# Two transformer blocks with modulated norms, latent attention, retention and feed-forward

A Trainium2 kernel in Tile, and a series of changes to it. Each change is traced through the code, then its result is given.

The kernel carries 256 tokens of width 1024 in two 128-row tiles, `xr`, through two blocks of mixing, attention and feed-forward. Each projection weight block is loaded into a `raw` tile and split into high and low float32r halves; a product then takes three matmuls, issued by `mm3` or inline, that accumulate in PSUM banks tagged `acc`, `tr` and `at`. The Scalar and Vector engines evacuate PSUM and do norms, rotary terms and softmax, while GpSimd does small power steps and memsets. Tiles come from tagged pools with fixed slot counts, and Tile derives the waits from each tile's reads and writes, so slot lifetimes decide whether the program can proceed. Most modulation vectors from `w_ada` are accumulated by `ada_tick` between projection units, and `drive` interleaves two token halves with a lag of six units so that both use the same split weights.

## The inputs

The reference program's inputs, by name, type and shape:

~~~text
x: float32 [1, 256, 1024]
c: float32 [1, 1024]
ctx: float32 [1, 256, 1024]
c_ctx: float32 [1024]
w_ada: float32 [1, 1024, 6144]
b_ada: float32 [1, 6144]
g_norm1: float32 [1, 1024]
w_in: float32 [1, 1024, 2592]
g_q: float32 [1, 256]
w_uq: float32 [1, 256, 768]
g_kv: float32 [1, 256]
w_ukv: float32 [1, 256, 1024]
ret_decay: float32 [1, 2, 4]
g_ret: float32 [1, 512]
w_out: float32 [1, 1024, 1024]
g_norm2: float32 [1, 1024]
w_up: float32 [1, 1024, 5632]
conv_w: float32 [1, 3, 5632]
conv_b: float32 [1, 5632]
w_down: float32 [1, 2816, 1024]
g_final: float32 [1024]
mem_2: float32 [1, 256, 1024]
w_in_2: float32 [1, 1024, 2816]
sinks_2: float32 [1, 8]
hgrn_lb_2: float32 [2, 512]
hgrn_onorm_2: float32 [1, 128]
w_out_2: float32 [1, 1024, 1024]
g_mix_pre_2: float32 [1, 1024]
g_mix_post_2: float32 [1, 1024]
g_mem_2: float32 [1, 1024]
g_x_pre_2: float32 [1, 1024]
g_x_post_2: float32 [1, 1024]
wq_x_2: float32 [1, 1024, 1024]
wk_x_2: float32 [1, 1024, 1024]
wv_x_2: float32 [1, 1024, 1024]
wo_x_2: float32 [1, 1024, 1024]
g_ffn_pre_2: float32 [1, 1024]
g_ffn_post_2: float32 [1, 1024]
w_gate_2: float32 [1, 1024, 2816]
w_up_2: float32 [1, 1024, 2816]
w_down_2: float32 [1, 2816, 1024]
~~~

## The kernel

This version passes the check below. Parts that the changes do not touch are left out, as marked.

~~~python
import math
from contextlib import ExitStack
import numpy as np
import concourse.bass as bass
import concourse.tile as tile
from concourse import mybir
F32 = mybir.dt.float32
F32R = mybir.dt.float32r
BF16 = mybir.dt.bfloat16
U32 = mybir.dt.uint32
AF = mybir.ActivationFunctionType
ALU = mybir.AluOpType
AX = mybir.AxisListType
PSUM = bass.MemoryType.PSUM
P = 128
T = 256
D = 1024
KD = D // P
FF = 2816
KF = FF // P
EPS = 1e-6
LAG = 6
FM_COLS = {}
# ... lines 24 to 29 left out
NFM = _o
ROW_COLS = {}
# ... lines 32 to 36 left out
NROW = _o
CST = {}
# ... lines 39 to 51 left out
def body(tc, A, out):
    nc = tc.nc
    es = ExitStack()
    with es:
        _body(nc, tc, A, out, es)
def _body(nc, tc, A, out, es):
    pool = lambda name, bufs=1, **kw: es.enter_context(tc.tile_pool(name=name, bufs=bufs, **kw))
    cp = pool("cp")
    ps = pool("ps", space=PSUM)
    sm = pool("sm", bufs=3)
    per = pool("per")
    def acc_tile():
        return ps.tile([P, 512], F32, tag="acc", name="acc", bufs=4)
    def tr_tile():
        return ps.tile([P, 512], F32, tag="tr", name="tr", bufs=2)
    def at_tile():
        return ps.tile([P, 512], F32, tag="at", name="at", bufs=2)
    def small(w=1, tag="sm", bufs=None):
        kw = {} if bufs is None else {"bufs": bufs}
        return sm.tile([P, w], F32, tag=f"{tag}{w}", name=f"{tag}{w}", **kw)
    fm = cp.tile([P, NFM], F32, name="fm")
    nc.sync.dma_start(fm, A["fm"])
    FM = lambda n, i=None: (fm[:, FM_COLS[n][0]:FM_COLS[n][1]] if i is None
                            else fm[:, FM_COLS[n][0] + i:FM_COLS[n][0] + i + 1])
    def bc_row(dst, name, a=0, b=None):
        o, e = ROW_COLS[name]
        e = e if b is None else o + b
        o = o + a
        nc.sync.dma_start(dst, A["rows"][0:1, o:e].broadcast_to([P, e - o]))
    mhalf = cp.tile([P, 8], F32, name="mhalf")
    nc.vector.memset(mhalf, -0.5)
    ones = cp.tile([P, P], F32, name="ones")
    nc.vector.memset(ones, 1.0)
    ident = cp.tile([P, P], F32, name="ident")
    nc.sync.dma_start(ident, A["cst1"][:, 0:128])
    junk = cp.tile([P, 512], BF16, name="junk")
    def finish_rstd(ss, n, w=1, mul=None):
        r = small(w, "rs")
        nc.gpsimd.tensor_scalar(out=r, in0=ss, scalar1=1.0 / n, scalar2=EPS, op0=ALU.mult, op1=ALU.add)
        nc.gpsimd.tensor_tensor(out=r, in0=r, in1=mhalf[:, 0:w], op=ALU.pow)
        return r
    def rms(parts, n):
        parts = [p[:, i:min(i + 512, p.shape[-1])] for p in parts for i in range(0, p.shape[-1], 512)]
        ss = small(len(parts), "ss")
        for i, a in enumerate(parts):
            w = a.shape[-1]
            nc.scalar.activation(junk[:, 0:w], a, AF.Square, accum_out=ss[:, i:i + 1])
        if len(parts) > 1:
            s1 = small(1, "ss")
            nc.vector.tensor_tensor(out=s1, in0=ss[:, 0:1], in1=ss[:, 1:2], op=ALU.add)
            ss = s1
        return finish_rstd(ss, n)
    def split_from(h, l, src):
        nc.scalar.copy(h, src)
        nc.vector.tensor_tensor(out=l, in0=src, in1=h.bitcast(F32), op=ALU.subtract)
    def transpose_split(src, dh, dl, nblk):
        for b in range(0, nblk, 4):
            m = min(4, nblk - b)
            t = tr_tile()
            for j in range(m):
                nc.tensor.transpose(t[:, j * P:(j + 1) * P], src[:, (b + j) * P:(b + j + 1) * P], ident)
            tv = t[:, 0:m * P].rearrange("p (j n) -> p j n", j=m)
            split_from(dh[:, b:b + m, :], dl[:, b:b + m, :], tv)
    class Xt:
        def __init__(self, pl, tag, nk, n, bufs):
            self.h = pl.tile([P, nk, n], F32R, tag=tag + "h", name=tag + "h", bufs=bufs)
            self.l = pl.tile([P, nk, n], F32R, tag=tag + "l", name=tag + "l", bufs=bufs)
        def half(self, t):
            return self.h[:, :, t * P:(t + 1) * P], self.l[:, :, t * P:(t + 1) * P]
    def mm3(accs, xh, xl, wh, wl, first, last):
        for i, a in enumerate(accs):
            nc.tensor.matmul(a, lhsT=xh, rhs=wh[i], start=first, stop=False)
        for i, a in enumerate(accs):
            nc.tensor.matmul(a, lhsT=xh, rhs=wl[i], start=False, stop=False)
        for i, a in enumerate(accs):
            nc.tensor.matmul(a, lhsT=xl, rhs=wh[i], start=False, stop=last)
    class Weights:
        def __init__(self, pl, nraw, nsplit):
            self.base, self.nraw, self.nsplit = pl, nraw, nsplit
            self.ext, self.next, self.n = None, 0, 0
        def extend(self, pl, nsplit):
            self.ext, self.next, self.n = pl, nsplit, 0
        def raw(self):
            return self.base.tile([P, 1024], F32, tag="raw", name="raw", bufs=self.nraw)
        def pair(self):
            n = self.n
            self.n += 1
            late = self.ext is not None and (n // self.next) % 2
            pl, tag, bufs = (self.ext, "x", self.next) if late else (self.base, "w", self.nsplit)
            return [pl.tile([P, 1024], F32R, tag=tag + c, name=tag + c, bufs=bufs) for c in "hl"]
        def unit(self, ap, nk, width, gains=None):
            n = nk * width
            raw = self.raw()
            wh, wl = self.pair()
            if nk == 1:
                nc.sync.dma_start(raw[:, 0:n], ap)
            else:
                nc.sync.dma_start(raw[:, 0:n].rearrange("p (k n) -> p k n", k=nk),
                                  ap.rearrange("(k p) n -> p k n", p=P))
            if gains is None:
                nc.scalar.copy(wh[:, 0:n], raw[:, 0:n])
                nc.vector.tensor_tensor(out=wl[:, 0:n], in0=raw[:, 0:n], in1=wh[:, 0:n].bitcast(F32),
                                        op=ALU.subtract)
            else:
                for k in range(nk):
                    s = slice(k * width, (k + 1) * width)
                    nc.scalar.activation(wh[:, s], raw[:, s], AF.Copy, scale=gains[k])
                    nc.vector.scalar_tensor_tensor(out=wl[:, s], in0=raw[:, s], scalar=gains[k],
                                                   in1=wh[:, s].bitcast(F32), op0=ALU.mult,
                                                   op1=ALU.subtract)
            return wh, wl
    class Unit:
        def __init__(self, W, ap, ks, width, gain=None):
            self.W, self.ap, self.ks, self.width, self.gain = W, ap, ks, width, gain
            self.t = None
        def get(self):
            if self.t is None:
                g = None if self.gain is None else [FM(self.gain, k) for k in self.ks]
                self.t = self.W().unit(self.ap, len(self.ks), self.width, g)
            return self.t
    def units_for(W, w, c0, width, K, gain=None):
        nk = max(1, min(K, 1024 // width))
        res = []
        for k in range(0, K, nk):
            res.append(Unit(W, w[k * P:(k + nk) * P, c0:c0 + width], list(range(k, k + nk)), width, gain))
        return res
    def gemm_unit(accs, xs, u, K):
        wh, wl = u.get()
        for j, k in enumerate(u.ks):
            o = j * u.width
            step = u.width if u.width <= 512 else 512
            whs = [wh[:, o + i:o + i + step] for i in range(0, u.width, step)]
            wls = [wl[:, o + i:o + i + step] for i in range(0, u.width, step)]
            mm3(accs, xs[0][:, k, :], xs[1][:, k, :], whs, wls, k == 0, k == K - 1)
    xr = [per.tile([P, D], F32, name=f"xr{t}") for t in range(2)]
    KV = lambda shape, dt=F32: per.tile(list(shape), dt, tag="kv", name="kv", bufs=4)
    kTm = [KV((P, 4, T)) for _ in range(2)]
    vm = [KV((P, D)) for _ in range(2)]
    A2 = per.tile([P, 8], F32, name="A2")
    B2 = per.tile([P, 8], F32, name="B2")
    XT = lambda: Xt(per, "xT", 8, T, 2)
    bct = lambda: per.tile([P, D], F32, tag="bc", name="bc", bufs=2)
    WP = Weights(pool("wp"), 5, 4)
    W = lambda: WP
    silc = cp.tile([P, 8, 2], F32, name="silc")
    nc.scalar.activation(silc.rearrange("p k s -> p s k"), fm[:, 0:16].rearrange("p (s k) -> p s k", s=2), AF.Silu)
    with ExitStack() as e1:
        p1 = lambda name, bufs=1: e1.enter_context(tc.tile_pool(name=name, bufs=bufs))
        s = p1("s1")
        S8 = lambda shape=(P, 8, T), dt=F32: s.tile(list(shape), dt, tag="s8", name="s8", bufs=4)
        S4 = lambda shape=(P, 1024), dt=F32: s.tile(list(shape), dt, tag="s4", name="s4", bufs=9)
        S2 = lambda shape=(P, 512), dt=F32: s.tile(list(shape), dt, tag="s2", name="s2", bufs=5)
        S1 = lambda shape=(P, 256), dt=F32: s.tile(list(shape), dt, tag="s1k", name="s1k", bufs=3)
        c1 = s.tile([P, NC1 - 128], F32, name="c1")
        C1 = lambda n: c1[:, CST[n][0] - 128:CST[n][1] - 128]
        memr = []
        for t in range(2):
            m = S4()
            nc.sync.dma_start(m, A["mem"][t * P:(t + 1) * P, :])
            memr.append(m)
        memT_h = S8(dt=F32R)
        memT_l = S8(dt=F32R)
        for t in range(2):
            r = rms([memr[t]], D)
            mn = S4()
            nc.scalar.activation(mn, memr[t], AF.Copy, scale=r)
            transpose_split(mn, memT_h[:, :, t * P:(t + 1) * P], memT_l[:, :, t * P:(t + 1) * P], 8)
        def ada_acc(g, eng=None):
            a = S4()
            nc.gpsimd.memset(a, 0.0)
            o = ROW_COLS["b_ada"][0] + g * 1024
            nc.sync.dma_start(a[0:1, :], A["rows"][0:1, o:o + 1024])
            return a
        def ada_unit(g, k, accs):
            raw = W().raw()
            nc.sync.dma_start(raw, A["w_ada"][k * P:(k + 1) * P, g * 1024:(g + 1) * 1024])
            for a, off in accs:
                nc.vector.scalar_tensor_tensor(out=a, in0=raw, scalar=silc[:, k, off:off + 1], in1=a,
                                               op0=ALU.mult, op1=ALU.add)
        def ada_fm(acc, dst):
            for b in range(0, 8, 4):
                t = tr_tile()
                for j in range(4):
                    nc.tensor.matmul(t[:, j:j + 1], lhsT=acc[:, (b + j) * P:(b + j + 1) * P], rhs=ones[:, 0:1],
                                     start=True, stop=True)
                nc.vector.tensor_copy(dst[:, b:b + 4], t[:, 0:4])
        def ada_bc(acc, dst):
            for i in range(2):
                t = tr_tile()
                nc.tensor.matmul(t, lhsT=ones, rhs=acc[:, i * 512:(i + 1) * 512], start=True, stop=True)
                nc.scalar.copy(dst[:, i * 512:(i + 1) * 512], t)
        def scale_gain(dst, sc, gname):
            nc.vector.scalar_tensor_tensor(out=dst, in0=sc, scalar=1.0, in1=FM(gname), op0=ALU.add, op1=ALU.mult)
        acc0 = [ada_acc(0), ada_acc(0)]
        mem_steps = []
        for g in range(2):
            st = {}
            def k_step(u, i, g=g, st=st):
                if i == 0:
                    st["acc"] = [acc_tile(), acc_tile()]
                wh, wl = u.get()
                for j, k in enumerate(u.ks):
                    for wt, xt, fl in ((wh, memT_h, 0), (wh, memT_l, 1), (wl, memT_h, 2)):
                        for b in range(4):
                            nc.tensor.matmul(st["acc"][b // 2][:, (b % 2) * T:(b % 2 + 1) * T],
# ... lines 257 to 267 left out
            def v_step(u, i, g=g, st=st):
                if i == 0:
                    st["acc"] = [acc_tile(), acc_tile()]
                for t in range(2):
                    sl = slice(t * P, (t + 1) * P)
                    gemm_unit([st["acc"][t]], (memT_h[:, :, sl], memT_l[:, :, sl]), u, 8)
                    if i == 3:
                        nc.scalar.copy(vm[t][:, g * 512:(g + 1) * 512], st["acc"][t])
# ... lines 276 to 278 left out
        cnT = S8()
        def norm_T(src, dst, t):
            r = rms([src], D)
            n = S4()
            nc.scalar.activation(n, src, AF.Copy, scale=r)
            for b in range(0, 8, 4):
                tt = tr_tile()
                for j in range(4):
                    nc.tensor.transpose(tt[:, j * P:(j + 1) * P], n[:, (b + j) * P:(b + j + 1) * P], ident)
                nc.scalar.copy(dst[:, b:b + 4, t * P:(t + 1) * P], tt.rearrange("p (j n) -> p j n", j=4))
        sc_ps = [at_tile() for _ in range(2)]
        def ada_pe(k):
            raw = W().raw()
            nc.sync.dma_start(raw, A["w_ada"][k * P:(k + 1) * P, 1024:2048])
            for i in range(2):
                nc.tensor.matmul(sc_ps[i][0:2, :], lhsT=silc[:, k, :], rhs=raw[:, i * 512:(i + 1) * 512],
                                 start=k == 0, stop=k == 7)
        n_mem = 0
        for i in range(16):
# ... lines 298 to 318 left out
            if i == 9:
                for t in range(2):
                    norm_T(ctxr[t], cnT, t)
        scr = S4((2, 1024))
        for i in range(2):
            nc.scalar.copy(scr[:, i * 512:(i + 1) * 512], sc_ps[i][0:2, :])
        sct = tr_tile()
        for k in range(8):
            nc.tensor.transpose(sct[:, 2 * k:2 * k + 2], scr[:, k * P:(k + 1) * P], ident[0:2, 0:2])
        sc1 = small(16, "sc1", 1)
        for i in range(2):
            nc.vector.tensor_tensor(out=sc1[:, i * 8:i * 8 + 8], in0=sct[:, 0:16].rearrange("p (k s) -> p k s", s=2)[:, :, i],
                                    in1=FM("b_sc1"), op=ALU.add)
        def mod_split(xnT, acc_sh, sc, nm):
            sh = small(8, "mod" + nm, 1)
            ada_fm(acc_sh, sh)
            scale_gain(sc, sc, "g_norm1")
            X = XT()
            for k in range(8):
                if k % 2:
                    nc.scalar.activation(xnT[:, k, :], xnT[:, k, :], AF.Identity, scale=sc[:, k:k + 1],
                                         bias=sh[:, k:k + 1])
                else:
                    nc.vector.tensor_scalar(out=xnT[:, k, :], in0=xnT[:, k, :], scalar1=sc[:, k:k + 1],
                                            scalar2=sh[:, k:k + 1], op0=ALU.mult, op1=ALU.add)
                if k % 4 == 3:
                    q = slice(k - 3, k + 1)
                    split_from(X.h[:, q, :], X.l[:, q, :], xnT[:, q, :])
            return X
        hx = mod_split(xnT, acc0[0], sc1[:, 0:8], "x")
        for i in range(10, 16):
            mem_steps[i]()
        rdec = cp.tile([P, 8], F32, name="rdec")
        bc_row(rdec, "ret_decay")
        lg = cp.tile([P, 8], F32, name="lg")
        nc.scalar.activation(lg, rdec, AF.Exp)
        nc.vector.tensor_scalar(out=lg, in0=lg, scalar1=-1.0, scalar2=None, op0=ALU.mult)
        wst = cp.tile([P, 2, 2, 4], F32, name="wst")
        for d in range(2):
            for jc in range(2):
                nc.vector.tensor_scalar(out=wst[:, d, jc, :], in0=lg[:, d * 4:d * 4 + 4],
                                        scalar1=C1("wexp")[:, d * 2 + jc:d * 2 + jc + 1], scalar2=None, op0=ALU.mult)
        nc.scalar.activation(wst, wst, AF.Exp)
        rqT = S4((P, 4, T))
        rkT = S4((P, 4, T))
        vx = S4((P, 2, 512))
        vc = S4((P, 2, 512))
        kcf = S4((P, 2, 512))
        kcb = S4((P, 2, 512))
        ada_queue = [(g, k) for g in (2, 4, 3, 5) for k in range(8)]
        ada_cur = {}
        gt1 = bct()
        gt2 = bct()
        def ada_tick(n=1):
            for _ in range(n):
                if not ada_queue:
                    return
                g, k = ada_queue.pop(0)
                if k == 0:
                    ada_cur[g] = ada_acc(g)
                ada_unit(g, k, [(ada_cur[g], 0)])
                if k == 7:
                    a = ada_cur[g]
                    if g == 2:
                        ada_bc(a, gt1)
                    elif g == 5:
                        ada_bc(a, gt2)
                    elif g == 3:
                        ada_fm(a, B2)
                    else:
                        ada_fm(a, A2)
                        scale_gain(A2, A2, "g_norm2")
        def proj(c0, width, toks, ticks=(1, 0), mid=None):
            us = units_for(W, A["w_in"], c0, width, 8)
            accs = [[acc_tile()] for _ in toks]
            for i, u in enumerate(us):
                for a, xs in zip(accs, toks):
                    gemm_unit([a[0][:, 0:width]], xs, u, 8)
                ada_tick(ticks[i % 2])
                if i == 1 and mid is not None:
                    mid()
            return [a[0] for a in accs]
        TX = [hx.half(0), hx.half(1)]
        hc = []
        def ret_rope(acc, t, dstT):
            t1 = S2()
            t2 = S2()
            av = acc.rearrange("p (h s n) -> p h s n", h=4, s=2)
            t1v = t1.rearrange("p (h s n) -> p (h s) n", h=4, s=2)
            t2v = t2.rearrange("p (h s n) -> p h s n", h=4, s=2)
            cosb = C1("rcos")[:, t * 64:(t + 1) * 64].unsqueeze(1).broadcast_to([P, 8, 64])
            nc.vector.tensor_tensor(out=t1v, in0=acc.rearrange("p (h n) -> p h n", h=8), in1=cosb, op=ALU.mult)
            for sd in range(2):
                sn = C1("rsin")[:, t * 128 + sd * 64:t * 128 + (sd + 1) * 64].unsqueeze(1).broadcast_to([P, 4, 64])
                nc.vector.tensor_tensor(out=t2v[:, :, sd, :], in0=av[:, :, 1 - sd, :], in1=sn, op=ALU.mult)
            nc.vector.tensor_tensor(out=t1, in0=t1, in1=t2, op=ALU.add)
            tt = tr_tile()
            for h in range(4):
                nc.tensor.transpose(tt[:, h * P:(h + 1) * P], t1[:, h * P:(h + 1) * P], ident)
            nc.scalar.copy(dstT[:, :, t * P:(t + 1) * P], tt.rearrange("p (h n) -> p h n", h=4))
        accs = proj(544, 512, TX, mid=lambda: hc.append(mod_split(cnT, acc0[1], sc1[:, 8:16], "c")))
        TC = [hc[0].half(0), hc[0].half(1)]
        for t in range(2):
            ret_rope(accs[t], t, rqT)
        us = units_for(W, A["w_in"], 0, 544, 8)
        aq = [acc_tile() for _ in range(2)]
        akv = [acc_tile() for _ in range(2)]
        akc = [at_tile() for _ in range(2)]
        for u in us:
            wh, wl = u.get()
            k = u.ks[0]
            for t in range(2):
                xh, xl = TX[t][0][:, k, :], TX[t][1][:, k, :]
                mm3([aq[t][:, 0:256], akv[t][:, 0:288]], xh, xl, [wh[:, 0:256], wh[:, 256:544]],
                    [wl[:, 0:256], wl[:, 256:544]], k == 0, k == 7)
            for t in range(2):
                xh, xl = TC[t][0][:, k, :], TC[t][1][:, k, :]
                mm3([akc[t][:, 0:288]], xh, xl, [wh[:, 256:544]], [wl[:, 256:544]], k == 0, k == 7)
            ada_tick()
        cqT_h = S2((P, 2, T), F32R)
# ... lines 439 to 442 left out
        kpe = s.tile([P, 4, 32], F32, name="kpe")
        for t in range(2):
# ... lines 445 to 452 left out
            transpose_split(cq, cqT_h[:, :, t * P:(t + 1) * P], cqT_l[:, :, t * P:(t + 1) * P], 2)
        def rope32(dst, src, t, nh):
            cb = C1("mcos")[:, t * 32:(t + 1) * 32]
            sb = C1("msin")[:, t * 32:(t + 1) * 32]
            t1 = S1((P, nh, 32))
            t2 = S1((P, nh, 2, 2, 8))
            nc.vector.tensor_tensor(out=t1, in0=src, in1=cb.unsqueeze(1).broadcast_to([P, nh, 32]), op=ALU.mult)
            sv = src.rearrange("p h (r s e) -> p h r s e", r=2, s=2)
            sn = sb.rearrange("p (r s e) -> p r s e", r=2, s=2)
            for sd in range(2):
                nc.vector.tensor_tensor(out=t2[:, :, :, sd, :], in0=sv[:, :, :, 1 - sd, :],
                                        in1=sn[:, :, sd, :].unsqueeze(1).broadcast_to([P, nh, 2, 8]), op=ALU.mult)
            nc.vector.tensor_tensor(out=dst, in0=t1, in1=t2.rearrange("p h r s e -> p h (r s e)"), op=ALU.add)
# ... lines 466 to 508 left out
        for j in range(4):
            a = acc_tile()
            n = 0
            for k in range(2):
                wh, wl = wkv[k]
                for wt, xt in ((wh, ckT_h), (wh, ckT_l), (wl, ckT_h)):
                    nc.tensor.matmul(a, lhsT=wt[:, j * P:(j + 1) * P], rhs=xt[:, k, :], start=n == 0, stop=n == 5)
                    n += 1
# ... lines 517 to 519 left out
        for i in range(4):
            a = acc_tile()
            for k in range(2):
                wh, wl = wkv[k]
                sl = slice(i * P, (i + 1) * P)
                mm3([a], ckT_h[:, k, sl], ckT_l[:, k, sl], [wh[:, 512:1024]], [wl[:, 512:1024]], k == 0, k == 1)
            nc.scalar.copy(vkv[:, i, :], a)
        oX = XT()
        SC = 96.0 ** -0.5
        O_TILE = tr_tile
        def mla_half(t):
            o = O_TILE()
            sums = small(8, "sums")
            for h in range(8):
                sc = at_tile()
                nc.tensor.matmul(sc, lhsT=qTa[0:96, h, t * P:(t + 1) * P], rhs=kTa[h // 4][0:96, h % 4, :],
                                 start=True, stop=True)
                mx = small(1, "mx")
                nc.vector.tensor_reduce(out=mx, in_=sc, axis=AX.X, op=ALU.max)
                nc.vector.tensor_scalar(out=mx, in0=mx, scalar1=-SC, scalar2=None, op0=ALU.mult)
                pr = S2()
                nc.scalar.activation(pr, sc, AF.Exp, scale=SC, bias=mx, accum_out=sums[:, h:h + 1])
                tt = tr_tile()
                for j in range(4):
                    nc.tensor.transpose(tt[:, j * P:(j + 1) * P], pr[:, j * P:(j + 1) * P], ident)
                pT = S2()
                if h % 2:
                    nc.scalar.copy(pT, tt)
                else:
                    nc.vector.tensor_copy(pT, tt)
                for j in range(4):
                    nc.tensor.matmul(o[:, h * 64:(h + 1) * 64], lhsT=pT[:, j * P:(j + 1) * P],
                                     rhs=vkv[:, j, h * 64:(h + 1) * 64], start=j == 0, stop=j == 3)
            rc = small(8, "rc")
            nc.vector.reciprocal(rc, sums)
            os_ = S2()
            nc.vector.tensor_tensor(out=os_.rearrange("p (h e) -> p h e", h=8), in0=o.rearrange("p (h e) -> p h e", h=8),
                                    in1=rc.unsqueeze(2).broadcast_to([P, 8, 64]), op=ALU.mult)
            transpose_split(os_, oX.h[:, 0:4, t * P:(t + 1) * P], oX.l[:, 0:4, t * P:(t + 1) * P], 4)
# ... lines 559 to 562 left out
        for t in range(2):
            for d, dst in ((0, kcf), (1, kcb)):
                nc.vector.tensor_tensor(out=dst[:, t, :].rearrange("p (h e) -> p h e", h=4),
                                        in0=accs[2 + t].rearrange("p (h e) -> p h e", h=4),
                                        in1=wst[:, d, t, :].unsqueeze(2).broadcast_to([P, 4, P]), op=ALU.mult)
        accs = proj(1568, 512, TX + TC, (2, 1))
        for t in range(2):
            nc.scalar.copy(vx[:, t, :], accs[t])
        for t in range(2):
            nc.scalar.copy(vc[:, t, :], accs[2 + t])
        mla_half(1)
        KS = 128.0 ** -0.5
        yn = S4((P, 2, 512))
        cr = S4()
        nc.sync.dma_start(cr, A["cst1"][:, NC1:NCST1])
        ipos = cr[:, 768:1024]
        for h in range(4):
            hs = slice(h * P, (h + 1) * P)
            st = at_tile()
            for d, kc_ in ((0, kcf), (1, kcb)):
                for jc in range(2):
                    nc.tensor.matmul(st[:, d * P:(d + 1) * P], lhsT=kc_[:, jc, hs], rhs=vc[:, jc, hs],
                                     start=jc == 0, stop=jc == 1)
            sts = S1()
            nc.scalar.copy(sts, st[:, 0:256])
            qf = S1()
            qb = S1()
            nc.scalar.activation(qf, ipos, AF.Exp, scale=lg[:, h:h + 1])
            nc.vector.tensor_scalar(out=qb, in0=ipos, scalar1=-1.0, scalar2=float(T + 1), op0=ALU.mult, op1=ALU.add)
            nc.scalar.activation(qb, qb, AF.Exp, scale=lg[:, 4 + h:5 + h])
            nc.vector.tensor_tensor(out=qf, in0=qf, in1=rqT[:, h, :], op=ALU.mult)
            nc.vector.tensor_tensor(out=qb, in0=qb, in1=rqT[:, h, :], op=ALU.mult)
            ds_ = S2((P, 384))
            nc.vector.tensor_scalar(out=ds_, in0=cr[:, 384:768], scalar1=lg[:, 4 + h:5 + h], scalar2=None, op0=ALU.mult)
            nc.vector.scalar_tensor_tensor(out=ds_, in0=cr[:, 0:384], scalar=lg[:, h:h + 1], in1=ds_,
                                           op0=ALU.mult, op1=ALU.add)
            nc.scalar.activation(ds_, ds_, AF.Exp)
            at = at_tile()
            for jc in range(2):
                nc.tensor.matmul(at[:, jc * T:(jc + 1) * T], lhsT=rkT[:, h, jc * P:(jc + 1) * P], rhs=rqT[:, h, :],
                                 start=True, stop=True)
            aw = S2((P, 2, T))
            for jc in range(2):
                o = 128 - 128 * jc
                nc.vector.tensor_tensor(out=aw[:, jc, :], in0=at[:, jc * T:(jc + 1) * T],
                                        in1=ds_[:, o:o + T], op=ALU.mult)
            yp = acc_tile()
            bn = small(12, "bn", 2)
            mv = small(4, "mv", 2)
            for t in range(2):
                ts_ = slice(t * P, (t + 1) * P)
                y = yp[:, ts_]
                nc.tensor.matmul(y, lhsT=aw[:, 0, ts_], rhs=vx[:, 0, hs], start=True, stop=False)
                nc.tensor.matmul(y, lhsT=aw[:, 1, ts_], rhs=vx[:, 1, hs], start=False, stop=False)
                nc.tensor.matmul(y, lhsT=qf[:, ts_], rhs=sts[:, 0:P], start=False, stop=False)
                nc.tensor.matmul(y, lhsT=qb[:, ts_], rhs=sts[:, P:2 * P], start=False, stop=True)
            for t in range(2):
                nc.vector.bn_stats(out=bn[:, t * 6:t * 6 + 6], in_=yp[:, t * P:(t + 1) * P])
                nc.vector.bn_aggr(out=mv[:, t * 2:t * 2 + 2], in_=bn[:, t * 6:t * 6 + 6])
            rs = small(2, "grs", 2)
            nc.gpsimd.tensor_scalar(out=rs, in0=mv.rearrange("p (h s) -> p h s", s=2)[:, :, 1], scalar1=KS * KS,
                                    scalar2=EPS, op0=ALU.mult, op1=ALU.add)
            nc.gpsimd.tensor_tensor(out=rs, in0=rs, in1=mhalf[:, 0:2], op=ALU.pow)
            nc.gpsimd.tensor_scalar(out=rs, in0=rs, scalar1=KS, scalar2=None, op0=ALU.mult)
            for t in range(2):
                nc.vector.tensor_scalar(out=yn[:, t, hs], in0=yp[:, t * P:(t + 1) * P], scalar1=mv[:, 2 * t:2 * t + 1],
                                        scalar2=rs[:, t:t + 1], op0=ALU.subtract, op1=ALU.mult)
        gret = S2()
        bc_row(gret, "g_ret")
        accs = proj(2080, 512, TX, (2, 2))
        for t in range(2):
            gate = S2()
            nc.scalar.activation(gate, accs[t], AF.Silu)
            nc.vector.tensor_tensor(out=gate, in0=gate, in1=gret, op=ALU.mult)
            nc.vector.tensor_tensor(out=yn[:, t, :], in0=yn[:, t, :], in1=gate, op=ALU.mult)
            transpose_split(yn[:, t, :], oX.h[:, 4:8, t * P:(t + 1) * P], oX.l[:, 4:8, t * P:(t + 1) * P], 4)
        ada_tick(100)
    WP.extend(pool("wx"), 4)
    s2 = pool("s2")
    G4 = lambda shape=(P, 1024), dt=F32: s2.tile(list(shape), dt, tag="g4", name="g4", bufs=11)
    S2 = lambda shape=(P, 512), dt=F32: s2.tile(list(shape), dt, tag="t2", name="t2", bufs=3)
    c2 = s2.tile([P, NCST2], F32, name="c2")
    nc.sync.dma_start(c2, A["cst2"])
    C2 = lambda n: c2[:, CST2[n][0]:CST2[n][1]]
    shared = {}
    def once(name, f):
        if name not in shared:
            shared[name] = f()
        return shared[name]
    def drive(gens, lag):
        g0, g1 = gens
        n = 0
        live0 = live1 = True
        while live0 or live1:
            if live0:
                live0 = next(g0, "end") != "end"
            n += 1
            if live1 and (n > lag or not live0):
                live1 = next(g1, "end") != "end"
    def gemm(units, xs, K, nacc, width=512):
        accs = [acc_tile() for _ in range(nacc)]
        for u in units:
            gemm_unit([a[:, 0:width] for a in accs], xs, u, K)
            yield
        return accs
# ... lines 668 to 670 left out
    def seg1(t):
        accs = yield from gemm(wout_units, oX.half(t), 8, 2)
        for i in range(2):
            c = slice(i * 512, (i + 1) * 512)
            tmp = S2()
            nc.vector.tensor_tensor(out=tmp, in0=accs[i], in1=gt1[:, c], op=ALU.mult)
            nc.vector.tensor_tensor(out=xr[t][:, c], in0=xr[t][:, c], in1=tmp, op=ALU.add)
        r = rms([xr[t]], D)
        xn = G4()
        nc.scalar.activation(xn, xr[t], AF.Copy, scale=r)
        for b in range(0, 8, 4):
            tt = tr_tile()
            for j in range(4):
                nc.tensor.transpose(tt[:, j * P:(j + 1) * P], xn[:, (b + j) * P:(b + j + 1) * P], ident)
            hf = S2()
            for j in range(4):
                nc.vector.tensor_scalar(out=hf[:, j * P:(j + 1) * P], in0=tt[:, j * P:(j + 1) * P],
                                        scalar1=A2[:, b + j:b + j + 1], scalar2=B2[:, b + j:b + j + 1],
                                        op0=ALU.mult, op1=ALU.add)
            sl = (slice(None), slice(b, b + 4), slice(t * P, (t + 1) * P))
            split_from(h2.h[sl], h2.l[sl], hf.rearrange("p (j n) -> p j n", j=4))
        yield
        for part in range(2):
            a, = yield from gemm(up0_units[part], h2.half(t), 8, 1)
            u0 = once(f"u0{part}", lambda: G4((P, 2, 512)))
            nc.scalar.copy(u0[:, t, :], a)
    drive([seg1(0), seg1(1)], LAG)
    def conv_block(acc, f, dst):
        nc.scalar.activation(dst, acc, AF.Identity, scale=FM("conv1", f), bias=FM("conv_b", f))
        nc.vector.scalar_tensor_tensor(out=dst[:, 1:T], in0=acc[:, 0:T - 1], scalar=FM("conv0", f),
                                       in1=dst[:, 1:T], op0=ALU.mult, op1=ALU.add)
        nc.vector.scalar_tensor_tensor(out=dst[:, 0:T - 1], in0=acc[:, 1:T], scalar=FM("conv2", f),
                                       in1=dst[:, 0:T - 1], op0=ALU.mult, op1=ALU.add)
    def ffn_up(g):
        width = 512 if g < 5 else 256
        nb = width // P
        ya = G4((P, 4, T))
        yg = G4((P, 4, T))
        for part, dst in ((0, ya), (1, yg)):
            accs = [(tr_tile if part == 0 else at_tile)() for _ in range(nb // 2)]
            if g == 0:
                for b in range(nb):
                    for t in range(2):
                        nc.tensor.transpose(accs[b // 2][:, (b % 2) * T + t * P:(b % 2) * T + (t + 1) * P],
                                            shared[f"u0{part}"][:, t, b * P:(b + 1) * P], ident)
            for u in units_for(W, A["w_up"], part * FF + g * 512, width, 8) if g else ():
                wh, wl = u.get()
                for j, k in enumerate(u.ks):
                    for wt, xt, fl in ((wh, h2.h, 0), (wh, h2.l, 1), (wl, h2.h, 2)):
                        for b in range(nb):
                            nc.tensor.matmul(accs[b // 2][:, (b % 2) * T:(b % 2 + 1) * T],
                                             lhsT=wt[:, j * width + b * P:j * width + (b + 1) * P],
                                             rhs=xt[:, k, :], start=k == 0 and fl == 0 and b % 2 == 0,
                                             stop=k == 7 and fl == 2, skip_group_check=True)
            for b in range(nb):
                conv_block(accs[b // 2][:, (b % 2) * T:(b % 2 + 1) * T], part * KF + g * 4 + b, dst[:, b, :])
        nc.scalar.activation(yg[:, 0:nb, :], yg[:, 0:nb, :], AF.Silu)
        nc.vector.tensor_tensor(out=ya[:, 0:nb, :], in0=ya[:, 0:nb, :], in1=yg[:, 0:nb, :], op=ALU.mult)
        hh = G4((P, 4, T), F32R)
        hl = G4((P, 4, T), F32R)
        split_from(hh[:, 0:nb, :], hl[:, 0:nb, :], ya[:, 0:nb, :])
        return hh, hl
    def ffn_down(u, t, hT, accs):
        k = u.ks[0]
        hh, hl = hT[k // 4]
        sl = slice(t * P, (t + 1) * P)
        wh, wl = u.get()
        mm3(accs, hh[:, k % 4, sl], hl[:, k % 4, sl], [wh[:, 0:512], wh[:, 512:1024]],
            [wl[:, 0:512], wl[:, 512:1024]], k == 0, k == KF - 1)
    wdown_units = units_for(W, A["w_down"], 0, 1024, KF)
    hT1 = []
    dacc = [[acc_tile(), acc_tile()] for _ in range(2)]
    for g in range(6):
        hT1.append(ffn_up(g))
        if 1 <= g < 5:
            for u in wdown_units[4 * g - 4:4 * g]:
                for t in range(2):
                    ffn_down(u, t, hT1, dacc[t])
    ones_w2 = {
        "w_in": [units_for(W, A["w_in_2"], c0, w, 8, "g_mix_pre")
                 for c0, w in ((0, 512), (512, 256), (768, 512), (1280, 512), (1792, 512), (2304, 512))],
        "w_out": units_for(W, A["w_out_2"], 0, 1024, 8),
        "wq": units_for(W, A["wq_x"], 0, 1024, 8, "g_x_pre"),
        "wo": units_for(W, A["wo_x"], 0, 1024, 8),
        "gate": [units_for(W, A["w_gate"], g * 512, 512 if g < 5 else 256, 8, "g_ffn_pre") for g in range(6)],
        "up": [units_for(W, A["w_up2"], g * 512, 512 if g < 5 else 256, 8, "g_ffn_pre") for g in range(6)],
        "down": units_for(W, A["w_down2"], 0, 1024, KF),
    }
    bcs = {}
    def bc_once(name):
        if name not in bcs:
            bcs[name] = bct()
            bc_row(bcs[name], name)
        return bcs[name]
    onb = s2.tile([P, P], F32, name="onb")
    bc_row(onb, "onorm")
    snk = s2.tile([P, 8], F32, name="snk")
    bc_row(snk, "sinks")
    lbd = cp.tile([P, 8], F32, name="lbd")
    l0, l1 = FM("lb0"), FM("lb1")
    lmx = cp.tile([P, 4], F32, name="lmx")
# ... lines 772 to 777 left out
    lb = cp.tile([P, 4], F32, name="lb")
    lbm = cp.tile([P, 4], F32, name="lbm")
    nc.vector.tensor_tensor(out=lb, in0=lbd[:, 0:4], in1=lmx, op=ALU.mult)
    nc.vector.tensor_scalar(out=lbm, in0=lb, scalar1=-1.0, scalar2=1.0, op0=ALU.mult, op1=ALU.add)
    ATs = s2.tile([P, 512], F32, name="ATs")
    nc.gpsimd.memset(ATs, 0.0)
    def pair():
        g4 = G4()
        return g4[:, 0:512], g4[:, 512:1024]
    def post_norm(t, accs, gname):
        r = rms(accs, D)
        g = bc_once(gname)
        for i in range(2):
            c = slice(i * 512, (i + 1) * 512)
            tmp = S2()
            nc.vector.scalar_tensor_tensor(out=tmp, in0=accs[i], scalar=r, in1=g[:, c], op0=ALU.mult, op1=ALU.mult)
            nc.vector.tensor_tensor(out=xr[t][:, c], in0=xr[t][:, c], in1=tmp, op=ALU.add)
    def state():
        a, b = G4(), G4()
        return ([a[:, 0:512], a[:, 512:1024], b[:, 0:512]], b[:, 512:768],
                b[:, 768:1024].rearrange("p (c n) -> p c n", c=2))
# ... lines 799 to 890 left out
    def hgrn3(t, yh, gh):
        ts_ = slice(t * P, (t + 1) * P)
        nc.vector.tensor_tensor(out=yh, in0=yh, in1=gh, op=ALU.mult)
        yX = once("yX", XT)
        transpose_split(yh, yX.h[:, 4:8, ts_], yX.l[:, 4:8, ts_], 4)
# ... lines 896 to 1086 left out
    def ang(p, dim):
        inv = (f(10000.0) ** (-np.arange(0, dim, 2, dtype=f) / f(dim))).astype(f)
        return (p.astype(f)[:, None] * inv[None, :]).astype(f)
# ... lines 1090 to 1140 left out
def kernel(**inputs):
# ... lines 1142 to 1146 left out
    for name, a in _layout(inputs).items():
        arrays[f"in_{name}_dram"] = a
        aps[name] = nc.dram_tensor(f"in_{name}_dram", a.shape, mybir.dt.from_np(a.dtype), kind="ExternalInput").ap()
    out = nc.dram_tensor("out_0_dram", (T, D), F32, kind="ExternalOutput").ap()
# ... lines 1151 to 1155 left out
~~~

## The check

Each version is built for the chip and then run in the instruction-level simulator with its race detector on. The run must end, and the outputs must be finite and agree with the reference within bounds. A version can fail by a data race (a PSUM bank conflict among them), a semaphore race, a deadlock, NaN or inf, wrong values, a read of memory that it has not written, or a refusal by the build. The simulator fills memory that was never written with NaN and refuses most reads of bytes that still belong to an earlier tile. Tile gives a tile its slot at its first write; tiles of one tag take their slots in the order in which the code first writes them, while other ready work may be reordered; a deadlock over slots is found when the kernel is built.

## Change 1, to the kernel above

~~~diff
--- before.py
+++ after.py
@@ -346,8 +346,9 @@
                     split_from(X.h[:, q, :], X.l[:, q, :], xnT[:, q, :])
             return X
         hx = mod_split(xnT, acc0[0], sc1[:, 0:8], "x")
-        for i in range(10, 16):
-            mem_steps[i]()
+        mem_steps[10]()
+        mem_steps[11]()
+        hc = mod_split(cnT, acc0[1], sc1[:, 8:16], "c")
         rdec = cp.tile([P, 8], F32, name="rdec")
         bc_row(rdec, "ret_decay")
         lg = cp.tile([P, 8], F32, name="lg")
@@ -388,18 +389,16 @@
                     else:
                         ada_fm(a, A2)
                         scale_gain(A2, A2, "g_norm2")
-        def proj(c0, width, toks, ticks=(1, 0), mid=None):
+        def proj(c0, width, toks, ticks=(1, 0)):
             us = units_for(W, A["w_in"], c0, width, 8)
             accs = [[acc_tile()] for _ in toks]
             for i, u in enumerate(us):
                 for a, xs in zip(accs, toks):
                     gemm_unit([a[0][:, 0:width]], xs, u, 8)
                 ada_tick(ticks[i % 2])
-                if i == 1 and mid is not None:
-                    mid()
             return [a[0] for a in accs]
         TX = [hx.half(0), hx.half(1)]
-        hc = []
+        TC = [hc.half(0), hc.half(1)]
         def ret_rope(acc, t, dstT):
             t1 = S2()
             t2 = S2()
@@ -416,8 +415,9 @@
             for h in range(4):
                 nc.tensor.transpose(tt[:, h * P:(h + 1) * P], t1[:, h * P:(h + 1) * P], ident)
             nc.scalar.copy(dstT[:, :, t * P:(t + 1) * P], tt.rearrange("p (h n) -> p h n", h=4))
-        accs = proj(544, 512, TX, mid=lambda: hc.append(mod_split(cnT, acc0[1], sc1[:, 8:16], "c")))
-        TC = [hc[0].half(0), hc[0].half(1)]
+        for i in range(12, 16):
+            mem_steps[i]()
+        accs = proj(544, 512, TX)
         for t in range(2):
             ret_rope(accs[t], t, rqT)
         us = units_for(W, A["w_in"], 0, 544, 8)
@@ -526,9 +526,8 @@
             nc.scalar.copy(vkv[:, i, :], a)
         oX = XT()
         SC = 96.0 ** -0.5
-        O_TILE = tr_tile
         def mla_half(t):
-            o = O_TILE()
+            o = acc_tile()
             sums = small(8, "sums")
             for h in range(8):
                 sc = at_tile()
@@ -576,6 +575,8 @@
         cr = S4()
         nc.sync.dma_start(cr, A["cst1"][:, NC1:NCST1])
         ipos = cr[:, 768:1024]
+        ineg = S1()
+        nc.vector.tensor_scalar(out=ineg, in0=ipos, scalar1=-1.0, scalar2=float(T + 1), op0=ALU.mult, op1=ALU.add)
         for h in range(4):
             hs = slice(h * P, (h + 1) * P)
             st = at_tile()
@@ -588,8 +589,7 @@
             qf = S1()
             qb = S1()
             nc.scalar.activation(qf, ipos, AF.Exp, scale=lg[:, h:h + 1])
-            nc.vector.tensor_scalar(out=qb, in0=ipos, scalar1=-1.0, scalar2=float(T + 1), op0=ALU.mult, op1=ALU.add)
-            nc.scalar.activation(qb, qb, AF.Exp, scale=lg[:, 4 + h:5 + h])
+            nc.scalar.activation(qb, ineg, AF.Exp, scale=lg[:, 4 + h:5 + h])
             nc.vector.tensor_tensor(out=qf, in0=qf, in1=rqT[:, h, :], op=ALU.mult)
             nc.vector.tensor_tensor(out=qb, in0=qb, in1=rqT[:, h, :], op=ALU.mult)
             ds_ = S2((P, 384))
~~~

The change calls `mod_split` for `cnT` before `mem_steps[12]` to `mem_steps[15]`, gives `mla_half` an `acc_tile` for `o`, and computes `ineg` once before the head loop. Two things are to be checked: whether the three `s1k` slots serve `ineg`, `sts`, `qf` and `qb` through all four heads, and whether the four `acc` slots can hold `o` alongside every accumulator live around `mla_half`.

`S1` gives tag `s1k` three slots. `ineg` is written before the head loop, and `nc.scalar.activation(qb, ineg, AF.Exp, scale=lg[:, 4 + h:5 + h])` reads it in all four heads, so it keeps one slot until head 3. In head 0 `sts` takes the second slot and `qf` the third; `qb` is the fourth tile and needs its slot at that activation.

`sts` is read by `nc.tensor.matmul(y, lhsT=qb[:, ts_], rhs=sts[:, P:2 * P], start=False, stop=True)`, which needs `qb`. `qf` is last read at `t = 1`, in the same bank of `yp`, behind the `t = 0` group that ends with that matmul. `ineg` is released only after the `qb` of head 3. Three slots are held, every release needs `qb`, and `qb` needs a release.

At the printed call `mla_half(1)`, the four accumulators of `accs = proj(1568, 512, TX + TC, (2, 1))` are emptied by the `vx` and `vc` copies above it. Those copies do not need `o`, so `o` gets an `acc` slot there. The head loop is what cannot proceed.

Verdict: it deadlocks.

Result: the version deadlocked.

~~~text
DeadlockException: Deadlock detected!
Tile raw_2383 (needed by I-2384, InstDMACopy from kernel.py::227) is waiting for a slot of tag 'raw' (without tag= or offset=, a tile's tag is its name) of pool 'wp' (bufs=5); all of that tag's slots are held by raw_2332, raw_2335, raw_2356, raw_2359, raw_2380.
Tile s1k_2103 (needed by I-2105, InstActivation from kernel.py::592) is waiting for a slot of tag 's1k' (without tag= or offset=, a tile's tag is its name) of pool 's1' (bufs=3); all of that tag's slots are held by s1k_2093, s1k_2100, s1k_2102.
Tile at_2200 (needed by I-2201, InstMatmult from kernel.py::602) is waiting for a slot of tag 'at' (without tag= or offset=, a tile's tag is its name) of pool 'ps' (bufs=2); all of that tag's slots are held by at_2139, at_2183.
[cut]
~~~

## Change 2, to the kernel above

This one passes the check and is taken as given; some later changes start from it.

~~~diff
--- before.py
+++ after.py
@@ -346,8 +346,9 @@
                     split_from(X.h[:, q, :], X.l[:, q, :], xnT[:, q, :])
             return X
         hx = mod_split(xnT, acc0[0], sc1[:, 0:8], "x")
-        for i in range(10, 16):
-            mem_steps[i]()
+        mem_steps[10]()
+        mem_steps[11]()
+        hc = mod_split(cnT, acc0[1], sc1[:, 8:16], "c")
         rdec = cp.tile([P, 8], F32, name="rdec")
         bc_row(rdec, "ret_decay")
         lg = cp.tile([P, 8], F32, name="lg")
@@ -388,18 +389,16 @@
                     else:
                         ada_fm(a, A2)
                         scale_gain(A2, A2, "g_norm2")
-        def proj(c0, width, toks, ticks=(1, 0), mid=None):
+        def proj(c0, width, toks, ticks=(1, 0)):
             us = units_for(W, A["w_in"], c0, width, 8)
             accs = [[acc_tile()] for _ in toks]
             for i, u in enumerate(us):
                 for a, xs in zip(accs, toks):
                     gemm_unit([a[0][:, 0:width]], xs, u, 8)
                 ada_tick(ticks[i % 2])
-                if i == 1 and mid is not None:
-                    mid()
             return [a[0] for a in accs]
         TX = [hx.half(0), hx.half(1)]
-        hc = []
+        TC = [hc.half(0), hc.half(1)]
         def ret_rope(acc, t, dstT):
             t1 = S2()
             t2 = S2()
@@ -416,8 +415,9 @@
             for h in range(4):
                 nc.tensor.transpose(tt[:, h * P:(h + 1) * P], t1[:, h * P:(h + 1) * P], ident)
             nc.scalar.copy(dstT[:, :, t * P:(t + 1) * P], tt.rearrange("p (h n) -> p h n", h=4))
-        accs = proj(544, 512, TX, mid=lambda: hc.append(mod_split(cnT, acc0[1], sc1[:, 8:16], "c")))
-        TC = [hc[0].half(0), hc[0].half(1)]
+        for i in range(12, 16):
+            mem_steps[i]()
+        accs = proj(544, 512, TX)
         for t in range(2):
             ret_rope(accs[t], t, rqT)
         us = units_for(W, A["w_in"], 0, 544, 8)
@@ -526,9 +526,8 @@
             nc.scalar.copy(vkv[:, i, :], a)
         oX = XT()
         SC = 96.0 ** -0.5
-        O_TILE = tr_tile
         def mla_half(t):
-            o = O_TILE()
+            o = acc_tile()
             sums = small(8, "sums")
             for h in range(8):
                 sc = at_tile()
~~~

## Change 3, to the kernel above

~~~diff
--- before.py
+++ after.py
@@ -58,7 +58,7 @@
     pool = lambda name, bufs=1, **kw: es.enter_context(tc.tile_pool(name=name, bufs=bufs, **kw))
     cp = pool("cp")
     ps = pool("ps", space=PSUM)
-    sm = pool("sm", bufs=3)
+    sm = pool("sm", bufs=6)
     per = pool("per")
     def acc_tile():
         return ps.tile([P, 512], F32, tag="acc", name="acc", bufs=4)
@@ -191,7 +191,7 @@
     B2 = per.tile([P, 8], F32, name="B2")
     XT = lambda: Xt(per, "xT", 8, T, 2)
     bct = lambda: per.tile([P, D], F32, tag="bc", name="bc", bufs=2)
-    WP = Weights(pool("wp"), 5, 4)
+    WP = Weights(pool("wp"), 4, 4)
     W = lambda: WP
     silc = cp.tile([P, 8, 2], F32, name="silc")
     nc.scalar.activation(silc.rearrange("p k s -> p s k"), fm[:, 0:16].rearrange("p (s k) -> p s k", s=2), AF.Silu)
~~~

The change raises the `sm` pool's default from three to six buffers and lowers the number of `raw` weight slots in `WP` from five to four. Two things are to be checked: whether all pools together still fit in SBUF with the extra `sm` slots, and whether four `raw` slots suffice for every weight and `w_ada` load without one waiting on a release that cannot come.

A `raw` tile is 1024 floats, 4096 bytes per partition, so going from five to four frees 4096 bytes. The printed `sm` tags without their own `bufs` are `rs1`, `ss1`, `ss2`, `sums8`, `mx1` and `rc8`, each at most eight floats, or 32 bytes. Three more slots cost 96 bytes per tag, 576 in all. The `sc1`, `mod`, `bn`, `mv` and `grs` tiles pass an explicit count and do not grow. Both pools are entered on `es` and live through the whole kernel, so on the printed tags the total falls at every point; it would take 37 more tags of that size in the left-out lines to undo it.

In the printed lines `raw` tiles are taken in `unit`, `ada_unit` and `ada_pe`. Each loads its tile and issues all its readers before it ends: a copy and a subtract per block, one `scalar_tensor_tensor` per accumulator, or two matmuls. `Unit` caches only `wh` and `wl`, whose slot counts are unchanged. A `raw` tile therefore waits on a pair slot, freed by matmuls on pairs already split, or on its accumulator. Neither needs a later `raw` tile, so four slots keep turning over.

Verdict: it passes the check.

Result: the version passed the check.

## Change 4, on top of change 2

~~~diff
--- before.py
+++ after.py
@@ -58,7 +58,7 @@
     pool = lambda name, bufs=1, **kw: es.enter_context(tc.tile_pool(name=name, bufs=bufs, **kw))
     cp = pool("cp")
     ps = pool("ps", space=PSUM)
-    sm = pool("sm", bufs=3)
+    sm = pool("sm", bufs=6)
     per = pool("per")
     def acc_tile():
         return ps.tile([P, 512], F32, tag="acc", name="acc", bufs=4)
@@ -142,7 +142,8 @@
         def unit(self, ap, nk, width, gains=None):
             n = nk * width
             raw = self.raw()
-            wh, wl = self.pair()
+            wh, _wl = self.pair()
+            wl = raw.bitcast(F32R)
             if nk == 1:
                 nc.sync.dma_start(raw[:, 0:n], ap)
             else:
@@ -191,7 +192,7 @@
     B2 = per.tile([P, 8], F32, name="B2")
     XT = lambda: Xt(per, "xT", 8, T, 2)
     bct = lambda: per.tile([P, D], F32, tag="bc", name="bc", bufs=2)
-    WP = Weights(pool("wp"), 5, 4)
+    WP = Weights(pool("wp"), 4, 4)
     W = lambda: WP
     silc = cp.tile([P, 8, 2], F32, name="silc")
     nc.scalar.activation(silc.rearrange("p k s -> p s k"), fm[:, 0:16].rearrange("p (s k) -> p s k", s=2), AF.Silu)
@@ -201,7 +202,7 @@
         S8 = lambda shape=(P, 8, T), dt=F32: s.tile(list(shape), dt, tag="s8", name="s8", bufs=4)
         S4 = lambda shape=(P, 1024), dt=F32: s.tile(list(shape), dt, tag="s4", name="s4", bufs=9)
         S2 = lambda shape=(P, 512), dt=F32: s.tile(list(shape), dt, tag="s2", name="s2", bufs=5)
-        S1 = lambda shape=(P, 256), dt=F32: s.tile(list(shape), dt, tag="s1k", name="s1k", bufs=3)
+        S1 = lambda shape=(P, 256), dt=F32: s.tile(list(shape), dt, tag="s1k", name="s1k", bufs=4)
         c1 = s.tile([P, NC1 - 128], F32, name="c1")
         C1 = lambda n: c1[:, CST[n][0] - 128:CST[n][1] - 128]
         memr = []
@@ -382,8 +383,6 @@
                     a = ada_cur[g]
                     if g == 2:
                         ada_bc(a, gt1)
-                    elif g == 5:
-                        ada_bc(a, gt2)
                     elif g == 3:
                         ada_fm(a, B2)
                     else:
@@ -575,6 +574,8 @@
         cr = S4()
         nc.sync.dma_start(cr, A["cst1"][:, NC1:NCST1])
         ipos = cr[:, 768:1024]
+        ineg = S1()
+        nc.vector.tensor_scalar(out=ineg, in0=ipos, scalar1=-1.0, scalar2=float(T + 1), op0=ALU.mult, op1=ALU.add)
         for h in range(4):
             hs = slice(h * P, (h + 1) * P)
             st = at_tile()
@@ -587,8 +588,7 @@
             qf = S1()
             qb = S1()
             nc.scalar.activation(qf, ipos, AF.Exp, scale=lg[:, h:h + 1])
-            nc.vector.tensor_scalar(out=qb, in0=ipos, scalar1=-1.0, scalar2=float(T + 1), op0=ALU.mult, op1=ALU.add)
-            nc.scalar.activation(qb, qb, AF.Exp, scale=lg[:, 4 + h:5 + h])
+            nc.scalar.activation(qb, ineg, AF.Exp, scale=lg[:, 4 + h:5 + h])
             nc.vector.tensor_tensor(out=qf, in0=qf, in1=rqT[:, h, :], op=ALU.mult)
             nc.vector.tensor_tensor(out=qb, in0=qb, in1=rqT[:, h, :], op=ALU.mult)
             ds_ = S2((P, 384))
@@ -628,7 +628,7 @@
                                         scalar2=rs[:, t:t + 1], op0=ALU.subtract, op1=ALU.mult)
         gret = S2()
         bc_row(gret, "g_ret")
-        accs = proj(2080, 512, TX, (2, 2))
+        accs = proj(2080, 512, TX, (0, 0))
         for t in range(2):
             gate = S2()
             nc.scalar.activation(gate, accs[t], AF.Silu)
@@ -694,6 +694,7 @@
             u0 = once(f"u0{part}", lambda: G4((P, 2, 512)))
             nc.scalar.copy(u0[:, t, :], a)
     drive([seg1(0), seg1(1)], LAG)
+    gt2 = bct()
     def conv_block(acc, f, dst):
         nc.scalar.activation(dst, acc, AF.Identity, scale=FM("conv1", f), bias=FM("conv_b", f))
         nc.vector.scalar_tensor_tensor(out=dst[:, 1:T], in0=acc[:, 0:T - 1], scalar=FM("conv0", f),
@@ -736,6 +737,22 @@
         wh, wl = u.get()
         mm3(accs, hh[:, k % 4, sl], hl[:, k % 4, sl], [wh[:, 0:512], wh[:, 512:1024]],
             [wl[:, 0:512], wl[:, 512:1024]], k == 0, k == KF - 1)
+    acc5 = [None]
+    def ada5(k):
+        if k == 0:
+            acc5[0] = G4()
+            nc.gpsimd.memset(acc5[0], 0.0)
+            o = ROW_COLS["b_ada"][0] + 5 * 1024
+            nc.sync.dma_start(acc5[0][0:1, :], A["rows"][0:1, o:o + 1024])
+        raw = W().raw()
+        nc.sync.dma_start(raw, A["w_ada"][k * P:(k + 1) * P, 5 * 1024:6 * 1024])
+        nc.vector.scalar_tensor_tensor(out=acc5[0], in0=raw, scalar=silc[:, k, 0:1], in1=acc5[0],
+                                       op0=ALU.mult, op1=ALU.add)
+        if k == 7:
+            for i in range(2):
+                t = tr_tile()
+                nc.tensor.matmul(t, lhsT=ones, rhs=acc5[0][:, i * 512:(i + 1) * 512], start=True, stop=True)
+                nc.scalar.copy(gt2[:, i * 512:(i + 1) * 512], t)
     wdown_units = units_for(W, A["w_down"], 0, 1024, KF)
     hT1 = []
     dacc = [[acc_tile(), acc_tile()] for _ in range(2)]
@@ -745,6 +762,9 @@
             for u in wdown_units[4 * g - 4:4 * g]:
                 for t in range(2):
                     ffn_down(u, t, hT1, dacc[t])
+            if g < 3:
+                for k in range(4 * g - 4, 4 * g):
+                    ada5(k)
     ones_w2 = {
         "w_in": [units_for(W, A["w_in_2"], c0, w, 8, "g_mix_pre")
                  for c0, w in ((0, 512), (512, 256), (768, 512), (1280, 512), (1792, 512), (2304, 512))],
~~~

The change stores each weight's low half in its `raw` tile, resizes pools, hoists `ineg`, and adds `ada5` to fill `gt2` during the feed-forward. Two things are to be checked: whether four `raw` slots hold every cached low half until its last reader, including `seg1` at `LAG`, and whether every group in `ada_queue` reaches its intended destination, `A2` holding group 4 when `seg1` reads it.

`wl = raw.bitcast(F32R)` keeps a `raw` tile in use until the last matmul on its low half, and `WP` has four such slots. `seg1(1)` rereads the units that `seg1(0)` cached. On `wout_units` this resolves: the two accumulators of `seg1(1)` come next in `acc` order, so its matmuls on unit 0 can run early.

In `gemm(up0_units[part], h2.half(t), 8, 1)` a 512-wide unit covers two K blocks, so a part has four units. The four of part 0 fill the four slots until `seg1(1)` multiplies by them. `drive` brings `seg1(0)` to part 1 at step 14 and `seg1(1)` to part 0 at step 16, and `acc` tiles are first written in that order. The part 1 accumulator of `seg1(0)` needs a fifth `raw` tile; that tile needs `seg1(1)` to read part 0; that read must follow the part 1 accumulator. The circle is closed.

`ada_queue` still holds group 5, which now falls to `else` and overwrites `A2` after group 4. That spoils values only in a run, and the build stops first.

Verdict: it deadlocks.

Result: the version deadlocked.

~~~text
DeadlockException: Deadlock detected!
Tile raw_2672 (needed by I-2675, InstDMACopy from kernel.py::150) is waiting for a slot of tag 'raw' (without tag= or offset=, a tile's tag is its name) of pool 'wp' (bufs=4); all of that tag's slots are held by raw_2597, raw_2615, raw_2633, raw_2651.
If the tiles on a line above must be live at the same time, raise bufs= for their tag or give some of them another tag.
  line 1170, in kernel: with _tile.TileContext(nc) as tc:
~~~

## Change 5, on top of change 2

~~~diff
--- before.py
+++ after.py
@@ -232,9 +232,9 @@
             for b in range(0, 8, 4):
                 t = tr_tile()
                 for j in range(4):
-                    nc.tensor.matmul(t[:, j:j + 1], lhsT=acc[:, (b + j) * P:(b + j + 1) * P], rhs=ones[:, 0:1],
-                                     start=True, stop=True)
-                nc.vector.tensor_copy(dst[:, b:b + 4], t[:, 0:4])
+                    nc.tensor.transpose(t[:, j * P:(j + 1) * P], acc[:, (b + j) * P:(b + j + 1) * P], ident)
+                nc.vector.tensor_reduce(out=dst[:, b:b + 4], in_=t.rearrange("p (j n) -> p j n", j=4),
+                                        axis=AX.X, op=ALU.add)
         def ada_bc(acc, dst):
             for i in range(2):
                 t = tr_tile()
@@ -335,12 +335,8 @@
             scale_gain(sc, sc, "g_norm1")
             X = XT()
             for k in range(8):
-                if k % 2:
-                    nc.scalar.activation(xnT[:, k, :], xnT[:, k, :], AF.Identity, scale=sc[:, k:k + 1],
-                                         bias=sh[:, k:k + 1])
-                else:
-                    nc.vector.tensor_scalar(out=xnT[:, k, :], in0=xnT[:, k, :], scalar1=sc[:, k:k + 1],
-                                            scalar2=sh[:, k:k + 1], op0=ALU.mult, op1=ALU.add)
+                nc.vector.tensor_scalar(out=xnT[:, k, :], in0=xnT[:, k, :], scalar1=sc[:, k:k + 1],
+                                        scalar2=sh[:, k:k + 1], op0=ALU.mult, op1=ALU.add)
                 if k % 4 == 3:
                     q = slice(k - 3, k + 1)
                     split_from(X.h[:, q, :], X.l[:, q, :], xnT[:, q, :])
~~~

The change makes `ada_fm` transpose `acc` blocks and sum them with `tensor_reduce`, and makes `mod_split` modulate every block with `tensor_scalar` on the Vector engine. Two things are to be checked: whether the reduce over the last axis of `t` gives the same per-column sums in `dst` as the `ones` matmul did, and whether `tensor_scalar` applies `sc` and `sh` to odd blocks as the activation did.

The old matmul summed each column of `acc` over its 128 partitions against `ones[:, 0:1]`. Each transpose now puts column `m` of a block into partition `m`, so its 128 values lie along the free axis at `t[:, j * P:(j + 1) * P]`. Four blocks of 128 write all 512 floats, exactly one 2 KiB bank. `t.rearrange("p (j n) -> p j n", j=4)` leaves `n` = 128 as the last axis, so `axis=AX.X` adds those 128 values and gives four results for `dst[:, b:b + 4]`; `b` = 0 and 4 cover all eight. The Trainium skill's PSUM page lets the Vector engine read one PSUM tensor, and `t` is the only one. Only the order and rounding of the additions change.

The activation computed `Identity(scale * in + bias)` with `sc[:, k:k + 1]` and `sh[:, k:k + 1]`. `tensor_scalar` multiplies by the same `scalar1`, then adds the same `scalar2`. Input and output are the identical slice, so no element is overwritten before its read. `split_from` at `k` = 3 and 7 reads four finished blocks, ordered by their writes to `xnT`.

Verdict: it passes the check.

Result: the version passed the check.
